# Moving two layer-0 modulation vectors from TensorE to VectorE dot products in the mix phase, with an earlier Silu of the conditioning rows and a ScalarE first convolution tap

A Trainium2 kernel in Tile, reviewed for correctness before it was run.

## The reference

~~~python
import jax
import jax.numpy as jnp
from jax import lax
import numpy as np
D_MODEL = 1024
BATCH = 1
SEQ = 256
DEPTH = 2
GRID_W = 64
CTX_LEN = 256
HEAD_DIM = 128
N_HEADS = D_MODEL // HEAD_DIM
N_KV_HEADS = N_HEADS // 4
Q_GROUP = N_HEADS // N_KV_HEADS
Q_BLOCK = 128
ATTN_SCALE = HEAD_DIM ** -0.5
ROPE_THETA = 10000.0
ROPE_PAIRS = HEAD_DIM // 4
CONV_WIDTH = 31
CONV_CH = D_MODEL
POOL_WINDOWS = (2, 4, 8, 16)
POOL_GROUPS = len(POOL_WINDOWS)
POOL_CH = D_MODEL
POOL_GROUP_CH = POOL_CH // POOL_GROUPS
N_BRANCH = 3
D_FF = 2816
FFN_CONV_WIDTH = 3
N_MOD = 6
ATTN_W = N_HEADS * HEAD_DIM
KV_W = N_KV_HEADS * HEAD_DIM
Q_END = ATTN_W
K_END = Q_END + KV_W
V_END = K_END + KV_W
CONV_END = V_END + 2 * CONV_CH
POOL_END = CONV_END + POOL_CH
D_IN = POOL_END + N_BRANCH * D_MODEL
DEEPNORM_ALPHA = (2 * DEPTH) ** 0.25
DEEPNORM_BETA = (8 * DEPTH) ** -0.25
LN_EPS = 1e-5
RMS_EPS = 1e-6
kernel_name = "hybrid_gated_parallel_diffusion_trunk"
def layer_norm(t, g, b):
    tf = t.astype(jnp.float32)
    mu = jnp.mean(tf, axis=-1, keepdims=True)
    var = jnp.mean(jnp.square(tf - mu), axis=-1, keepdims=True)
    return ((tf - mu) * lax.rsqrt(var + LN_EPS)).astype(t.dtype) * g + b
def rms_norm(t, g):
    tf = t.astype(jnp.float32)
    ms = jnp.mean(jnp.square(tf), axis=-1, keepdims=True)
    return (tf * lax.rsqrt(ms + RMS_EPS)).astype(t.dtype) * g
def ada_mod(cond, w, b, n):
    m = jax.nn.silu(cond) @ w[:, :n * D_MODEL] + b[:n * D_MODEL]
    return m.reshape(m.shape[:-1] + (n, D_MODEL))
def modulate(h, shift, scale):
    return h * (1.0 + scale) + shift
def axial_rope_tables(n_tokens):
    n_rows = n_tokens // GRID_W
    row = jnp.repeat(jnp.arange(n_rows, dtype=jnp.float32), GRID_W)
    col = jnp.tile(jnp.arange(GRID_W, dtype=jnp.float32), n_rows)
    inv_freq = ROPE_THETA ** (-jnp.arange(ROPE_PAIRS, dtype=jnp.float32) / ROPE_PAIRS)
    ang = jnp.stack([row, col], axis=-1)[..., None] * inv_freq
    return jnp.cos(ang), jnp.sin(ang)
def apply_rope(t, cos, sin):
    b, n, h, _ = t.shape
    tf = t.astype(jnp.float32).reshape(b, n, h, 2, 2, ROPE_PAIRS)
    t1, t2 = tf[..., 0, :], tf[..., 1, :]
    c = cos[None, :, None]
    s = sin[None, :, None]
    out = jnp.stack([t1 * c - t2 * s, t1 * s + t2 * c], axis=-2)
    return out.reshape(t.shape).astype(t.dtype)
def kv_heads(z_kv, k_gain):
    lead = z_kv.shape[:-1]
    k = rms_norm(z_kv[..., :KV_W].reshape(lead + (N_KV_HEADS, HEAD_DIM)), k_gain)
    v = z_kv[..., KV_W:].reshape(lead + (N_KV_HEADS, HEAD_DIM))
    return k, v
def qkv_heads(z, q_gain, k_gain):
    q = rms_norm(z[..., :Q_END].reshape(z.shape[:-1] + (N_HEADS, HEAD_DIM)), q_gain)
    k, v = kv_heads(z[..., Q_END:V_END], k_gain)
    return q, k, v
def latent_attention(q, k_lat, v_lat, k_ctx, v_ctx):
    b, n = q.shape[0], q.shape[1]
    k_all = jnp.concatenate([k_ctx, k_lat], axis=1)
    v_all = jnp.concatenate([v_ctx, v_lat], axis=1)
    n_blk = n // Q_BLOCK
    qb = jnp.moveaxis(q.reshape(b, n_blk, Q_BLOCK, N_KV_HEADS, Q_GROUP, HEAD_DIM), 1, 0)
    def block(qi):
        s = jnp.einsum('bqhgd,bkhd->bhgqk', qi, k_all, preferred_element_type=jnp.float32) * ATTN_SCALE
        p = jax.nn.softmax(s, axis=-1).astype(v_all.dtype)
        return jnp.einsum('bhgqk,bkhd->bqhgd', p, v_all)
    o = lax.map(block, qb)
    return jnp.moveaxis(o, 0, 1).reshape(b, n, ATTN_W)
def context_attention(q, k, v):
    b, n = q.shape[0], q.shape[1]
    qg = q.reshape(b, n, N_KV_HEADS, Q_GROUP, HEAD_DIM)
    s = jnp.einsum('bqhgd,bkhd->bhgqk', qg, k, preferred_element_type=jnp.float32) * ATTN_SCALE
    p = jax.nn.softmax(s, axis=-1).astype(v.dtype)
    return jnp.einsum('bhgqk,bkhd->bqhgd', p, v).reshape(b, n, ATTN_W)
def depthwise_conv(t, w, b):
    k = w.shape[0]
    y = lax.conv_general_dilated(
        t, w[:, None, :], window_strides=(1,), padding=[((k - 1) // 2, k // 2)],
        dimension_numbers=('NWC', 'WIO', 'NWC'), feature_group_count=t.shape[-1])
    return y + b
def conformer_conv(u, dw_w, dw_b, ln_g, ln_b, pw_w, pw_b):
    a, gt = jnp.split(u, 2, axis=-1)
    h = depthwise_conv(a * jax.nn.sigmoid(gt), dw_w, dw_b)
    h = jax.nn.silu(layer_norm(h, ln_g, ln_b))
    return h @ pw_w + pw_b
def multiscale_pool(u, pool_w, pool_scale):
    b, n, _ = u.shape
    uf = u.astype(jnp.float32)
    cs = jnp.pad(jnp.cumsum(uf, axis=1), ((0, 0), (1, 0), (0, 0)))
    t = jnp.arange(n)
    outs = []
    for g, w in enumerate(POOL_WINDOWS):
        lo = jnp.clip(t - w // 2, 0, n)
        hi = jnp.clip(t - w // 2 + w, 0, n)
        sl = slice(g * POOL_GROUP_CH, (g + 1) * POOL_GROUP_CH)
        seg = cs[:, :, sl]
        win_sum = jnp.take(seg, hi, axis=1) - jnp.take(seg, lo, axis=1)
        cnt = (hi - lo).astype(jnp.float32)[None, :, None]
        outs.append(win_sum / cnt - uf[:, :, sl])
    pooled = jnp.stack(outs, axis=2).astype(u.dtype)
    mixed = jnp.einsum('blgi,gio->blgo', pooled, pool_w)
    return mixed.reshape(b, n, POOL_CH) * pool_scale
def merge_branches(z, attn_o, conv_dw_w, conv_dw_b, conv_ln_g, conv_ln_b, conv_pw_w, conv_pw_b,
                   pool_w, pool_scale, w_out, b_out):
    conv_o = conformer_conv(z[..., V_END:CONV_END], conv_dw_w, conv_dw_b, conv_ln_g, conv_ln_b,
                            conv_pw_w, conv_pw_b)
    pool_o = multiscale_pool(z[..., CONV_END:POOL_END], pool_w, pool_scale)
    gates = jax.nn.sigmoid(z[..., POOL_END:].reshape(z.shape[:-1] + (N_BRANCH, D_MODEL)))
    m = gates[..., 0, :] * attn_o + gates[..., 1, :] * conv_o + gates[..., 2, :] * pool_o
    return m @ w_out + b_out
def conv_ffn(h, w_up, dw_w, dw_b, w_down):
    a, u = jnp.split(h @ w_up, 2, axis=-1)
    a = depthwise_conv(a, dw_w, dw_b)
    return (jax.nn.silu(a) * u) @ w_down
def setup_inputs(seed: int = 0) -> dict:
    key = jax.random.key(seed)
    ks = iter(jax.random.split(key, 32))
    def nrm(shape, scale):
        return jax.random.normal(next(ks), shape, jnp.float32) * scale
    L = DEPTH
    D = D_MODEL
    return {
        'x': nrm((BATCH, SEQ, D), 1.0),
        'c': nrm((BATCH, D), 1.0),
        'ctx': nrm((BATCH, CTX_LEN, D), 1.0),
        'c_ctx': nrm((D,), 1.0),
        'w_ada': nrm((L, D, N_MOD * D), 0.5 * D ** -0.5),
        'b_ada': nrm((L, N_MOD * D), 0.02),
        'w_in': nrm((L, D, D_IN), D ** -0.5),
        'b_in': nrm((L, D_IN), 0.02),
        'q_gain': 1.0 + nrm((L, HEAD_DIM), 0.02),
        'k_gain': 1.0 + nrm((L, HEAD_DIM), 0.02),
        'conv_dw_w': nrm((L, CONV_WIDTH, CONV_CH), CONV_WIDTH ** -0.5),
        'conv_dw_b': nrm((L, CONV_CH), 0.02),
        'conv_ln_g': 1.0 + nrm((L, CONV_CH), 0.02),
        'conv_ln_b': nrm((L, CONV_CH), 0.02),
        'conv_pw_w': nrm((L, CONV_CH, D), CONV_CH ** -0.5),
        'conv_pw_b': nrm((L, D), 0.02),
        'pool_w': nrm((L, POOL_GROUPS, POOL_GROUP_CH, POOL_GROUP_CH), POOL_GROUP_CH ** -0.5),
        'pool_scale': 1.0 + nrm((L, POOL_CH), 0.1),
        'w_out': nrm((L, D, D), DEEPNORM_BETA * D ** -0.5),
        'b_out': nrm((L, D), 0.02),
        'ln1_g': 1.0 + nrm((L, D), 0.02),
        'ln1_b': nrm((L, D), 0.02),
        'ln2_g': 1.0 + nrm((L, D), 0.02),
        'ln2_b': nrm((L, D), 0.02),
        'w_up': nrm((L, D, 2 * D_FF), D ** -0.5),
        'ffn_dw_w': nrm((L, FFN_CONV_WIDTH, D_FF), FFN_CONV_WIDTH ** -0.5),
        'ffn_dw_b': nrm((L, D_FF), 0.02),
        'w_down': nrm((L, D_FF, D), DEEPNORM_BETA * D_FF ** -0.5),
    }
def reference(x, c, ctx, c_ctx, w_ada, b_ada, w_in, b_in, q_gain, k_gain,
              conv_dw_w, conv_dw_b, conv_ln_g, conv_ln_b, conv_pw_w, conv_pw_b,
              pool_w, pool_scale, w_out, b_out, ln1_g, ln1_b, ln2_g, ln2_b,
              w_up, ffn_dw_w, ffn_dw_b, w_down):
    cos, sin = axial_rope_tables(x.shape[1])
    for l in range(DEPTH):
        last = l == DEPTH - 1
        def mix(z, attn_o):
            return merge_branches(z, attn_o, conv_dw_w[l], conv_dw_b[l], conv_ln_g[l], conv_ln_b[l],
                                  conv_pw_w[l], conv_pw_b[l], pool_w[l], pool_scale[l],
                                  w_out[l], b_out[l])
        def ffn(h):
            return conv_ffn(h, w_up[l], ffn_dw_w[l], ffn_dw_b[l], w_down[l])
        ml = ada_mod(c, w_ada[l], b_ada[l], N_MOD)[:, None]
        mc = ada_mod(c_ctx, w_ada[l], b_ada[l], 2 if last else N_MOD)
        hl = modulate(x, ml[..., 0, :], ml[..., 1, :])
        hc = modulate(ctx, mc[0], mc[1])
        zl = hl @ w_in[l] + b_in[l]
        q_l, k_l, v_l = qkv_heads(zl, q_gain[l], k_gain[l])
        q_l = apply_rope(q_l, cos, sin)
        k_l = apply_rope(k_l, cos, sin)
        if last:
            k_c, v_c = kv_heads(hc @ w_in[l][:, Q_END:V_END] + b_in[l][Q_END:V_END], k_gain[l])
        else:
            zc = hc @ w_in[l] + b_in[l]
            q_c, k_c, v_c = qkv_heads(zc, q_gain[l], k_gain[l])
        attn_l = latent_attention(q_l, k_l, v_l, k_c, v_c)
        x = layer_norm(DEEPNORM_ALPHA * x + ml[..., 2, :] * mix(zl, attn_l), ln1_g[l], ln1_b[l])
        x = layer_norm(DEEPNORM_ALPHA * x + ml[..., 5, :] * ffn(modulate(x, ml[..., 3, :], ml[..., 4, :])),
                       ln2_g[l], ln2_b[l])
        if not last:
            attn_c = context_attention(q_c, k_c, v_c)
            ctx = layer_norm(DEEPNORM_ALPHA * ctx + mc[2] * mix(zc, attn_c), ln1_g[l], ln1_b[l])
            ctx = layer_norm(DEEPNORM_ALPHA * ctx + mc[5] * ffn(modulate(ctx, mc[3], mc[4])),
                             ln2_g[l], ln2_b[l])
    return x
_drawn_inputs = setup_inputs
def setup_inputs(seed=0):
    import zlib
    import numpy as np
    out = dict(_drawn_inputs(seed))
    spreads = {}
    factors = {'ctx': 8.0,
     'c_ctx': 4.779,
     'b_ada': 5.272,
     'b_in': 8.0,
     'q_gain': 8.0,
     'k_gain': 8.0,
     'conv_dw_b': 8.0,
     'conv_ln_g': 53.038,
     'conv_ln_b': 49.801,
     'conv_pw_b': 37.945,
     'pool_scale': 7.399,
     'b_out': 22.359,
     'ffn_dw_b': 22.582}
    for name, (base, spread) in spreads.items():
        noise = np.random.default_rng([zlib.crc32(name.encode()), seed]).standard_normal(out[name].shape)
        drawn = base * np.exp(spread * noise) if base else spread * noise
        out[name] = jnp.asarray(drawn.astype(out[name].dtype))
    for name, factor in factors.items():
        out[name] = (out[name] * factor).astype(out[name].dtype)
    return out
~~~

## The kernel before

This version passed the check below.

Parts that the change does not touch are left out, as marked.

~~~python
from contextlib import ExitStack
import concourse.bass as bass
import concourse.tile as tile
from concourse import mybir
from concourse._compat import with_exitstack
F32 = mybir.dt.float32
F32R = mybir.dt.float32r
AF = mybir.ActivationFunctionType
ALU = mybir.AluOpType
AX = mybir.AxisListType
P = 128
DEPTH = 2
D = 1024
KT = 8
SEQ = 256
NTOK = 512
NH = 8
HD = 128
DFF = 2816
FT = 22
KTAPS = 31
Q_END, K_END, V_END = 1024, 1280, 1536
CONV_END, POOL_END = 3584, 4608
ALPHA = float((2 * DEPTH) ** 0.25)
LN_EPS = 1e-5
RMS_EPS = 1e-6
WINDOWS = (2, 4, 8, 16)
CH = 1024
NW = 5
NRAW = 5
NRAWT = 3
LA = 8
LA0 = 14
NCP = 6
NWARM = 16
LS = 3
NSLOT = 55
HOLD = 3
NFF = 3
S3 = (1, 0)
PV3 = (0, 0)
QLATE = 2
FLUSH = (13, 14)
LATER = 1
HEAD_AT = (0, 1, 2, 4, 5, 7, 9, 10)
MIX_AT = 4
GRP = 3
GATES = ((0, 2), (0, 5), (1, 2), (1, 5))
TAPS_LATER = 60
NTAPS = ((10, 6, 10, 1000), (12, 7, 11, 1000))
_VEC = [
    ("b_in", 60), ("b_ada", 48), ("dw_b", 8), ("cln_g", 8), ("cln_b", 8), ("pw_b", 8),
    ("pscale", 8), ("b_out", 8), ("ln1_g", 8), ("ln1_b", 8), ("ln2_g", 8), ("ln2_b", 8),
    ("fdw_b", 22), ("fdw_w", 66), ("dw_w", 248),
]
VOFF = {}
_o = 0
for _n, _w in _VEC:
    VOFF[_n] = _o
    _o += _w
NV = _o
_ADA = {(0, "mix"): ((0, 2), (0, 4), (0, 3)), (0, "up"): ((0, 5),), (1, "conv"): ((1, 2),), (1, "up"): ((1, 5),)}
_ADT = {(0, "up"): ((1, 1),), (0, "down"): ((1, 0), (1, 4), (1, 3))}
PRE = [("conv", 1, j, h) for j in range(8) for h in range(2)] + [("kv", 1, k) for k in range(4)]
PRE += [("q", 1, c, k) for c in range(2) for k in range(4)]
def _spread(main, extra):
    res, n = [], 0
    for i, x in enumerate(main):
        res.append(x)
        while n < len(extra) and n * len(main) < (i + 1) * len(extra):
            res.append(extra[n])
            n += 1
    return res
def weight_order(l):
    o = [("conv", l, j, h) for j in range(8) for h in range(2)]
    o += [("kv", l, k2) for k2 in range(4)]
    o += [("q", l, c, k2) for c in range(2) for k2 in range(4)]
    for n in range(16):
        b, i = (("g0", "g2", "pool")[n % 3], n // 3) if n < 12 else ("g1", n - 12)
        o += [(b, l, 2 * i), (b, l, 2 * i + 1)]
        if n >= MIX_AT and (n - MIX_AT) % 3 == 0 and n - MIX_AT < 12:
            o.append(("plw", l, (n - MIX_AT) // 3))
    o += [("pw", l, c) for c in range(8)]
    ada = {
        ph: [("ada", a, m, k) for a, m in _ADA.get((l, ph), ()) for k in range(KT)] for ph in ("mix", "conv", "up")
    }
    adt = {ph: [("adt", a, m, c) for a, m in _ADT.get((l, ph), ()) for c in range(KT)] for ph in ("up", "down")}
    o = o[:GRP] + ada["conv"] + _spread(o[GRP:], ada["mix"])
    o += [("wout", 0, h, p) for h in range(2) for p in range(4)] if l == 0 else [("wout", 1, k) for k in range(KT)]
    up = [("up", l, j, h) for j in range(FT) for h in range(2)]
    o += up[:GRP] + ada["up"] + _spread(up[GRP:], _spread([("pre",) + it for it in PRE if l == 0], adt["up"]))
    if l == 0:
        down = [("down", 0, h, p) for h in range(2) for p in range(FT // 2)]
        o += _spread(down[:-HOLD - 2], adt["down"]) + down[-HOLD - 2:]
    else:
        o += [("down", 1, k) for k in range(FT)]
    return o
def full_order():
    first = [[("ad0", 0, q, k) for k in range(KT)] for q in range(4)]
    xs = [[("x", 0, 2 * q), ("x", 0, 2 * q + 1)] for q in range(4)]
    o = weight_order(0)
    conv = [x for x in o if x[0] == "conv"][:NCP]
    res = first[0] + xs[0] + conv[:2] + first[1][:4] + conv[2:3] + first[1][4:] + conv[3:4] + xs[1]
    res += first[2][:4] + conv[4:5] + first[2][4:] + conv[5:6] + xs[2] + xs[3] + first[3]
    return res + [x for x in o if x not in conv] + weight_order(1)
ORDER = full_order()
def width(it):
    if it[0] in ("x", "pre"):
        return 0
    if it[0] in ("plw", "ad0"):
        return 512
    return 1024
OFFSET, _o = {}, 0
for _it in ORDER:
    OFFSET[_it] = _o
    _o += P * width(_it)
NWST = _o
OFFSET.update((("pre",) + it, OFFSET[it]) for it in PRE)
@with_exitstack
def trunk(ctx: ExitStack, tc: tile.TileContext, xT, xn, cT, crow, wst, vec, brow, grow, rows, bgate, rope, icnt, ident, out):
    nc = tc.nc
    V, A, G, PE, SP = nc.vector, nc.scalar, nc.gpsimd, nc.tensor, nc.sync
    const = ctx.enter_context(tc.tile_pool(name="const", bufs=1))
    wp = ctx.enter_context(tc.tile_pool(name="wp", bufs=NW))
    sp = ctx.enter_context(tc.tile_pool(name="sp", bufs=1))
    st = ctx.enter_context(tc.tile_pool(name="st", bufs=4))
    dp = ctx.enter_context(tc.tile_pool(name="dp", bufs=1, space=bass.MemoryType.DRAM))
    pmm = ctx.enter_context(tc.tile_pool(name="pmm", bufs=4, space=bass.MemoryType.PSUM))
    pax = ctx.enter_context(tc.tile_pool(name="pax", bufs=3, space=bass.MemoryType.PSUM))
    pad = ctx.enter_context(tc.tile_pool(name="pad", bufs=1, space=bass.MemoryType.PSUM))
# ... lines 131 to 134 left out
    def S(dt=F32, name="s"):
        return sp.tile([P, 512], dt, tag="s", name=uid(name), bufs=NSLOT)
# ... lines 137 to 148 left out
    def mmb():
        return pmm.tile([P, 512], F32, tag="mm", name=uid("mm"))
    def aux():
        return pax.tile([P, 512], F32, tag="ax", name=uid("ax"))
    def sm(w, name, bufs=None):
        return st.tile([P, w], F32, tag=f"sm_{name}", name=uid(name), bufs=bufs)
    ID = const.tile([P, P], F32, name="ID")
    ct = const.tile([P, KT, 2], F32, name="ct")
    A.dma_start(ct, cT.rearrange("p (k s) -> p k s", s=2))
    A.dma_start(ID, ident)
    vt = [const.tile([P, NV], F32, name=f"vt{l}") for l in range(DEPTH)]
    A.dma_start(vt[0], vec[0])
    ic = const.tile([P, 4, 2, 8], F32, name="ic")
    mhalf = const.tile([P, 4], F32, name="mhalf")
    V.memset(mhalf, -0.5)
    def col(l, name, j, n=1):
        o = VOFF[name] + j
        return vt[l][:, o:o + n]
    loads = []
    def load(dst, src, behind=True):
        i = SP.dma_start(dst, src).ins
        if behind and loads:
            tc.add_manual_dep(
# ... lines 172 to 179 left out
    only = []
    others = [i for i, it in enumerate(ORDER) if it[0] not in ("ada", "adt", "pre", "ad0", "x")]
    sides = [i for i, it in enumerate(ORDER) if it[0] in ("adt", "pre")]
    def side(i):
        return sides[0] - LA <= i <= sides[-1]
    scr = {}
    ahead = [([j for j in others if j > i] + [len(ORDER) - 1] * LS)[LS - 1] for i in range(len(ORDER))]
    def load_to(i):
        while nxt["load"] <= min(i, len(ORDER) - 1):
# ... lines 189 to 200 left out
            if it[0] == "pre":
                w = CH
            if it[0] == "ada" and it[3] == 0 and it[1:3] in GATES:
                bias_of[it[1:3]] = S(name="bg")
                load(bias_of[it[1:3]][:, :256], bgate[GATES.index(it[1:3])], False)
            if it[0] in ("adt", "pre") or (not side(nxt["load"]) and nxt["load"] % (NRAW + NRAWT) >= NRAW):
                t = wp.tile([P, CH], F32, tag="rawt", name=f"rawt{nxt['load']}", bufs=NRAWT)
            else:
                t = wp.tile([P, CH], F32, tag="raw", name=f"raw{nxt['load']}", bufs=NRAW)
            load(t[:, :w], wst[o:o + P * w].rearrange("(p c) -> p c", p=P), bool(strict) or it[0] == "adt")
            raw[it] = t
            nxt["load"] += 1
    def split_to(i):
        while nxt["split"] <= min(i, len(ORDER) - 1):
# ... lines 215 to 217 left out
            load_to(n)
            if it[0] in ("ada", "adt", "pre", "ad0", "x"):
                continue
            w = width(it)
            r = raw.pop(it)
            if strict and it == ("conv", 0, 2, 1):
                split[it] = tuple(tuple(S(F32R, "w") for _ in range(2)) for _ in range(2))
                for x, (hi, lo) in enumerate(zip(*split[it])):
# ... lines 226 to 229 left out
            hi = wp.tile([P, CH], F32R, tag="hi", name=f"hi{n}")
            lo = wp.tile([P, CH], F32R, tag="lo", name=f"lo{n}")
# ... lines 232 to 237 left out
    def take(it):
        while True:
# ... lines 240 to 242 left out
            split_to(i if strict or only else ahead[i])
            if ORDER[i][0] not in ("ada", "adt", "pre") and unfinished:
                unfinished[0][0] -= 1
                if not unfinished[0][0]:
                    unfinished.pop(0)[1]()
            if ORDER[i] == it:
                return raw.pop(it) if it[0] == "ad0" else split.pop(it)
            if ORDER[i][0] == "ada":
                ada(*ORDER[i][1:])
            elif ORDER[i][0] in ("adt", "pre"):
                due.append(ORDER[i])
    def take_ada():
        while ORDER[nxt["use"]][0] in ("ada", "adt", "pre"):
            i = nxt["use"]
            nxt["use"] += 1
            load_to(i + LA)
            if ORDER[i][0] == "ada":
                ada(*ORDER[i][1:])
            else:
                due.append(ORDER[i])
# ... lines 263 to 267 left out
    sc = const.tile([P, KT, 32], F32, name="sc")
    V.memset(sc, 0.0)
    A.activation(sc[:, :, 0:2], ct, AF.Silu)
    mods = {}
    ada_ps = {}
# ... lines 273 to 284 left out
    def ada(l, m, k):
        w = raw.pop(("ada", l, m, k))
        if k == 0:
            ada_ps[l, m] = pad.tile([P, 256], F32, tag="ad", name=uid("ad"))
# ... lines 289 to 293 left out
        if k == KT - 1:
            del ada_ps[l, m]
            row = sm(256, "adarow", bufs=1)
            if (l, m) in GATES:
                V.tensor_tensor(row, ps, bias_of.pop((l, m))[:, :256], op=ALU.add)
                gate_row[l, m] = dp.tile([2, D], F32, name=uid("grow"))
# ... lines 300 to 307 left out
    cb = const.tile([P, 2, D], F32, name="cb")
    prod = const.tile([P, D], F32, name="prod")
    def adt(l, m, c):
        w = raw.pop(("adt", l, m, c))
        n = 2 if l == 0 or m < 2 else 1
        if c == 0:
            mods[l, m] = const.tile([P, KT, 2], F32, name=f"mod{l}_{m}")
            if n == 1:
                G.memset(mods[l, m], 0.0)
        for s in range(n):
            tc.keep_in_program_order(V.tensor_tensor_reduce(
                prod, w, cb[:, s], 1.0, col(l, "b_ada", m * 8 + c), ALU.mult, ALU.add, mods[l, m][:, c, s:s + 1],
            ))
    def run_due(n):
        for _ in range(min(n, len(due))):
            it = due.pop(0)
            (adt if it[0] == "adt" else pre)(*it[1:])
    def pre(*it):
        r = raw.pop(("pre",) + it)
        hi = wp.tile([P, CH], F32R, tag="hi", name=uid("prehi"))
# ... lines 328 to 330 left out
        scr[it] = dp.tile([P, CH], F32, name=uid("scr"))
        load(scr[it], r, False)
    def ada_end(l, m, row):
# ... lines 334 to 336 left out
        mt = const.tile([P, KT, 2], F32, name=f"mod{l}_{m}")
# ... lines 338 to 391 left out
    class Norm:
        def __init__(self):
            self.nat, self.stats = {}, {}
        def feed(self, i, s, pair):
# ... lines 396 to 403 left out
            for tt in range(2):
                if (s, tt) not in self.stats:
                    self.stats[s, tt] = st.tile([P, 4, 6], F32, tag="bst", name=uid("bst"), bufs=5)
# ... lines 407 to 437 left out
    class Residual:
        def __init__(self, gates, res):
            self.gates, self.res, self.stats, self.mv = gates, res, {}, {}
        def evict(self, tt, h, ps):
# ... lines 442 to 444 left out
            if tt not in self.stats:
                self.stats[tt] = st.tile([P, 4, 6], F32, tag="bst", name=uid("bst"), bufs=5)
# ... lines 447 to 454 left out
        def norm(self, tt):
# ... lines 456 to 459 left out
            V.tensor_scalar(a, a, mv[:, 0:1], rs, op0=ALU.subtract, op1=ALU.mult)
            A.activation(b, b, AF.Identity, scale=rs, bias=nm)
        def back(self, i, s):
            a = aux()
# ... lines 464 to 470 left out
        def modulated(self, s, sA, sB, hs, T):
            for i in range(4):
                a = self.back(i, s)
                for c2 in range(2):
# ... lines 475 to 478 left out
                    src = a[:, half(c2)]
                    A.activation(hh[:, half(s)], src, AF.Identity, scale=sA[:, c, s:s + 1], bias=sB[:, c, s:s + 1])
                    t = ST(SEQ, name="h32")
                    V.tensor_scalar(
                        t[:, :SEQ], src, sA[:, c, s:s + 1], sB[:, c, s:s + 1], op0=ALU.mult, op1=ALU.add,
                    )
                    V.tensor_tensor(hl[:, half(s)], t[:, :SEQ], hh[:, half(s)].bitcast(F32), op=ALU.subtract)
        def scaled(self, tts, g, b):
            def one(x, h):
                tc.keep_in_program_order(V.scalar_tensor_tensor(x, x, ALPHA, g[h], op0=ALU.mult, op1=ALU.mult))
                tc.keep_in_program_order(V.tensor_tensor(x, x, b[h], op=ALU.add))
            return [lambda x=self.res[tt][h], h=h: one(x, h) for tt in tts for h in range(2)]
    def affine(l, name, shift, scale, tag):
        sA = const.tile([P, KT, 2], F32, name=f"sA{tag}")
        sB = const.tile([P, KT, 2], F32, name=f"sB{tag}")
        V.tensor_scalar(sA, scale, 1.0, None, op0=ALU.add)
        V.tensor_tensor(sB, sA, bc2(col(l, name + "_b", 0, 8)), op=ALU.mult)
        V.tensor_tensor(sB, sB, shift, op=ALU.add)
        V.tensor_tensor(sA, sA, bc2(col(l, name + "_g", 0, 8)), op=ALU.mult)
        return sA, sB
    def gate_tiles(l, m):
        return [row_tiles(gate_row[l, m][s:s + 1, :], "gate") for s in range(1 if l else 2)]
    def token_products(l, kind, src, r, between, after):
# ... lines 502 to 504 left out
        if l == 0:
            for h in range(2):
# ... lines 507 to 509 left out
                for p in range(n):
                    w = take(its[p])
                    for tt in range(4):
                        for x in range(2):
                            mm(pss[tt], 2 * p + x, tt, w, x * 512)
                    run_due(2)
                ws = [take(it) for it in its[n:]]
                for tt in range(4):
# ... lines 518 to 541 left out
    for m in range(2):
        mods[0, m] = const.tile([P, KT, 2], F32, name=f"mod0_{m}")
    one_p = const.tile([P, KT, 2], F32, name="one_p")
# ... lines 545 to 547 left out
    def ad0(q, ks):
        for k in ks:
            w = take(("ad0", 0, q, k))
            if k == 0:
                ad0_ps[q] = pad.tile([P, 256], F32, tag="ad", name=uid("ad"))
            for j in range(4):
                pin(PE.matmul(
                    ad0_ps[q][32 * j:32 * j + 32, :P], sc[:, k, :], w[:, j * P:(j + 1) * P], start=(k == 0), stop=(k == KT - 1),
                ))
    def ad0_end(q):
# ... lines 558 to 562 left out
        for m in (1, 0):
            o = 64 * (1 - m)
            pin(V.tensor_tensor(
                mods[0, m][:, hk, :], pt[:, o:o + 64].rearrange("p (j x) -> p j x", j=2)[:, :, 0:2],
                col(0, "b_ada", m * 8 + 2 * q, 2).unsqueeze(2).to_broadcast([P, 2, 2]), op=ALU.add,
            ))
        pin(V.tensor_scalar(one_p[:, hk, :], mods[0, 1][:, hk, :], 1.0, None, op0=ALU.add))
    def scaled(q):
        for k in (2 * q, 2 * q + 1):
            hi, h32, lo = S(F32R, name="hi"), S(name="h32"), S(F32R, name="xlo")
            for s in range(2):
                sh, sl = mods[0, 0][:, k, s:s + 1], one_p[:, k, s:s + 1]
                pin(A.activation(hi[:, half(s)], xr[k][:, half(s)], AF.Identity, scale=sl, bias=sh))
                pin(V.tensor_scalar(h32[:, half(s)], xr[k][:, half(s)], sl, sh, op0=ALU.mult, op1=ALU.add))
            pin(V.tensor_tensor(lo, h32, hi.bitcast(F32), op=ALU.subtract))
            hT.append((hi, lo))
    def conv_take(*ns):
        for n in ns:
            it = ("conv", 0, n // 2, n % 2)
            convpre[it] = take(it), mmb() if n < 4 else aux()
    def conv_mm(q, *ns):
        mm_by_k([convpre["conv", 0, n // 2, n % 2] for n in ns], hT, (2 * q, 2 * q + 1), NTOK)
    ad0(0, range(8))
    ad0_end(0)
# ... lines 587 to 612 left out
    conv_mm(2, 0, 1, 2, 3)
    ad0(3, range(8))
    conv_mm(2, 4)
    ad0_end(3)
    scaled(3)
    conv_mm(2, 5)
    conv_mm(3, *range(NCP))
    strict.clear()
    xres = None
    later = []
    for l in range(DEPTH):
        last = l == DEPTH - 1
        ns = 1 if last else 2
        T = ns * SEQ
        nt = T // P
        mixctx = ExitStack()
        mp = mixctx.enter_context(tc.tile_pool(name=f"mix{l}", bufs=1))
        bg = []
        def run_bg(phase):
            with tc.high_priority(offset=-TAPS_LATER):
                for _ in range(min(NTAPS[l][phase], len(bg))):
                    bg.pop(0)()
        gl, H = {}, {}
        cln = Norm()
        def taps(j):
            def first():
                H[j] = ST(T, name="H")
                V.tensor_scalar(
                    H[j][:, :T], gl[j][:, :T], col(l, "dw_w", 15 * 8 + j), col(l, "dw_b", j), op0=ALU.mult, op1=ALU.add,
                )
            def tap(k):
                d = k - 15
                a, b = max(0, -d), min(SEQ, SEQ - d)
                h, g = v3(H[j], ns), v3(gl[j], ns)
                V.scalar_tensor_tensor(
                    h[:, :, a:b], g[:, :, a + d:b + d], col(l, "dw_w", k * 8 + j), h[:, :, a:b], op0=ALU.mult, op1=ALU.add,
                )
            fs = [first]
            for k in range(KTAPS):
                if k != 15:
                    fs.append(lambda k=k: tap(k))
            return fs
        def cfeed(j):
            for s in range(ns):
                cln.feed(j // 2, s, (H[j - 1], H[j]))
        if l == 1:
            convpre = {it: (w, mmb()) for it, (w, _) in convpre.items()}
            mm_by_k(convpre.values(), hT, range(KT), T)
        for j in range(8):
            pa, pg = (
                convpre[it][1] if it in convpre else mmB(take(it), hT, T) for it in (("conv", l, j, 0), ("conv", l, j, 1))
            )
            sg = ST(T, name="sg")
            A.activation(sg[:, :T], pg[:, :T], AF.Sigmoid, bias=col(l, "b_in", 12 + 8 + j))
            gl[j] = ST(T, name="gl")
            V.scalar_tensor_tensor(
                gl[j][:, :T], pa[:, :T], col(l, "b_in", 12 + j), sg[:, :T], op0=ALU.add, op1=ALU.mult,
            )
            if j % 2:
                for f0, f1 in zip(taps(j - 1), taps(j)):
                    bg += [f0, f1]
                bg.append(lambda j=j: cfeed(j))
            run_bg(0)
            if j == 3:
                gr = mp.tile([P, 4, P], F32, name="gr")
                load(gr, grow[l:l + 1, :].to_broadcast([P, 512]).rearrange("p (a d) -> p a d", a=4))
                rt = S(name="rt").rearrange("p (a t d) -> p a t d", a=2, t=2)
                load(rt, rope.rearrange("p (a t d) -> p a t d", a=2, t=2))
                gc = mp.tile([P, 2, 2, 2, P], F32, name="gc")
                for a in range(2):
                    for b in range(2):
                        G.tensor_tensor(
                            gc[:, a, b], rt[:, b], gr[:, 2 * a + b:2 * a + b + 1, :].to_broadcast([P, 2, P]), op=ALU.mult,
                        )
                if l == 0:
                    load(vt[1], vec[1])
                    load(ic, icnt.to_broadcast([P, 64]).rearrange("p (g e t) -> p g e t", g=4, e=2))
                    load(cb, crow.to_broadcast([P, 2 * D]).rearrange("p (s d) -> p s d", s=2))
            if j == LATER:
                while later:
                    later.pop(0)()
        def natural(its, boff, nts):
            bq = mp.tile([P, 512], F32, tag="bq", name=uid("bq"), bufs=1)
            load(bq, brow[l:l + 1, boff:boff + 512].to_broadcast([P, 512]))
            pss = [mmb() for _ in range(nts)]
            for k2, it in enumerate(its):
                w = take(it)
                for tt in range(nts):
                    mm3(
                        pss[tt],
                        [(part(hT[2 * k2 + x], tt * P, (tt + 1) * P), part(w, x * 512, (x + 1) * 512)) for x in range(2)],
                        first=(k2 == 0), last=(k2 == 3),
                    )
            return pss, bq
        def squares(sb, n, bufs=None):
            sq = S(name="sq")
            ss = sm(4, "ss")
            for i in range(n):
                A.activation(sq[:, i * HD:(i + 1) * HD], sb[:, i * HD:(i + 1) * HD], AF.Square, accum_out=ss[:, i:i + 1])
            return ss
        def rotate(x, cg, sgn, o):
            b = S(name="rotb")
            b4 = b.rearrange("p (a h d) -> p a h d", a=2, h=2)
            if len(x.shape) == 3:
                b4 = b.rearrange("p (h d) -> p h d", h=4)
            lo, hi = (slice(None),) * (len(x.shape) - 1) + (slice(0, 64),), (slice(None),) * (len(x.shape) - 1) + (slice(64, P),)
            G.tensor_tensor(b4[lo], x[hi], sgn[lo], op=ALU.mult)
            G.tensor_tensor(b4[hi], x[lo], sgn[hi], op=ALU.mult)
            V.tensor_tensor(o, x, cg, op=ALU.mult)
            V.tensor_tensor(o, o, b4, op=ALU.add)
        kT = []
        pss, bq = natural([("kv", l, k2) for k2 in range(4)], 1024, 4)
        knat, vnat = [S(name="nat") for _ in range(2)], [S(name="nat") for _ in range(2)]
        for tt, ps in enumerate(pss):
            for d, n in enumerate((knat, vnat)):
                V.tensor_tensor(
                    n[tt // 2][:, (tt % 2) * 256:(tt % 2 + 1) * 256], ps[:, d * 256:(d + 1) * 256],
                    bq[:, d * 256:(d + 1) * 256], op=ALU.add,
                )
        krot = []
        for tp in range(2):
            ss = squares(knat[tp], 4)
            rs = sm(4, "krs")
            V.tensor_scalar(ss, ss, 1.0 / HD, RMS_EPS, op0=ALU.mult, op1=ALU.add)
            G.tensor_tensor(rs, ss, mhalf, op=ALU.pow)
            kn = S(name="kn")
            for i in range(4):
                A.activation(kn[:, i * HD:(i + 1) * HD], knat[tp][:, i * HD:(i + 1) * HD], AF.Copy, scale=rs[:, i:i + 1])
            o = S(name="rot")
            if tp == 0:
# ... lines 743 to 762 left out
        def queries(c):
            pss, bq = natural([("q", l, c, k2) for k2 in range(4)], 512 * c, nt)
            qrot = []
            for t, ps in enumerate(pss):
                qn = S(name="nat")
                V.tensor_tensor(qn, ps, bq, op=ALU.add)
                ss = squares(qn, 4)
                r = sm(4, "rq", bufs=9)
                V.tensor_scalar(ss, ss, HD * RMS_EPS, None, op0=ALU.add)
                G.tensor_tensor(r, ss, mhalf, op=ALU.pow)
                rq[c, t] = r
# ... lines 774 to 800 left out
        def softmax(p, ps_s, r):
            mx, nb, rs, ri = sm(1, "mx"), sm(1, "nb"), sm(1, "rs"), sm(1, "ri")
            V.tensor_reduce(mx, ps_s, axis=AX.X, op=ALU.max, negate=True)
            V.tensor_tensor(nb, mx, r, op=ALU.mult)
            A.activation(p, ps_s, AF.Exp, scale=r, bias=nb, accum_out=rs)
            V.reciprocal(ri, rs)
            A.activation(p, p, AF.Copy, scale=ri)
        def attn_probs(h):
            kv = h // 4
# ... lines 810 to 852 left out
        def gates(b, c):
            ps = mmB(take((f"g{b}", l, c)), hT, T)
            g = ST(T, name=f"g{b}")
            A.activation(g[:, :T], ps[:, :T], AF.Sigmoid, bias=col(l, "b_in", 36 + 8 * b + c))
            gate[b, c] = g
        def madd(c, src):
            V.tensor_tensor(mt[c][:, :T], mt[c][:, :T], src[:, :T], op=ALU.add)
        def pooled(g):
            w = 2 << g
            res = []
            for c2 in range(2):
                ps = mmB(take(("pool", l, 2 * g + c2)), hT, T)
                u = mp.tile([P, 2, 272], F32, tag="pu", name=uid("pu"), bufs=2)
                V.memset(u[:, :ns, 0:8], 0.0)
                V.memset(u[:, :ns, 264:272], 0.0)
                A.activation(u[:, :ns, 8:264], v3(ps, ns), AF.Identity, bias=col(l, "b_in", 28 + 2 * g + c2))
                cur = u
                for lev in range(g + 1):
                    a = 1 << lev
                    nx = mp.tile([P, 2, 272], F32, tag="pl", name=uid("pl"), bufs=3)
                    lo, hi = a, 272 - (a if lev else 0)
                    sh0, sh1 = (-1, 0) if lev == 0 else (-a // 2, a // 2)
                    V.tensor_tensor(
                        nx[:, :ns, lo:hi], cur[:, :ns, lo + sh0:hi + sh0], cur[:, :ns, lo + sh1:hi + sh1], op=ALU.add,
                    )
                    cur = nx
# ... lines 879 to 889 left out
        def mixed(g, pl):
            w = take(("plw", l, g))
            for c2 in range(2):
# ... lines 893 to 896 left out
                    [(part(w, k * 256 + c2 * P, k * 256 + c2 * P + P), part(pl[k], 0, T)) for k in range(2)],
                )
                t = ST(T, name="mx")
                V.scalar_tensor_tensor(
                    t[:, :T], ps[:, :T], col(l, "pscale", c), gate.pop((2, c))[:, :T], op0=ALU.mult, op1=ALU.mult,
                )
                madd(c, t)
        state, pls = {}, {}
        for n in range(16):
            if pend:
                q_transpose(*pend.pop(0))
            i, b = (n // 3, (0, 2, "pool")[n % 3]) if n < 12 else (n - 12, 1)
            if b == "pool":
                pls[i] = pooled(i)
            else:
                gates(b, 2 * i)
                gates(b, 2 * i + 1)
            for h in range(NH):
                at = HEAD_AT[h]
                if n == at + 2:
                    attn_out(h, state.pop(h))
                elif n == at + 1:
                    state[h] = attn_turn(state[h])
                elif n == at:
                    state[h] = attn_probs(h)
            if n >= MIX_AT and (n - MIX_AT) % 3 == 0 and n - MIX_AT < 12:
                mixed((n - MIX_AT) // 3, pls.pop((n - MIX_AT) // 3))
            run_bg(2 if n < FLUSH[l] else 3)
        for s in range(ns):
            cln.norm(s)
        cT_ = []
        for i in range(4):
            a = [cln.back(i, s) for s in range(ns)]
            for c2 in range(2):
                c = 2 * i + c2
                hi, sf = ST(T, F32R, "ch"), ST(T, name="cs")
                for t in (hi, sf):
                    for s in range(ns):
                        A.activation(
                            t[:, half(s)], a[s][:, half(c2)], AF.Silu, scale=col(l, "cln_g", c), bias=col(l, "cln_b", c),
                        )
                cT_.append((hi, lo_of(sf, hi, T, "c")))
        if l == 0:
            A.activation(cb, cb, AF.Silu)
        mT = []
        if l == 0:
            xres = [[], [], [], []]
        its = [(take(("pw", l, c)), mmb()) for c in range(GRP)]
        mm_by_k(its, cT_, range(KT), T)
        todo = []
        if l == 1:
            gates, ob = gate_tiles(l, 2), param_row(l, 0)
            g, b = param_row(0, 3), param_row(0, 4)
        for c in range(8):
            ps = its[c][1] if c < GRP else mmB(take(("pw", l, c)), cT_, T)
            if l == 0:
                xres[c // 2].append(S(name="x"))
                load(xres[c // 2][-1], xn[c // 2 * P:(c // 2 + 1) * P, c % 2 * 512:(c % 2 + 1) * 512], False)
            t = ST(T, name="pwo")
            V.scalar_tensor_tensor(
                t[:, :T], ps[:, :T], col(l, "pw_b", c), gate.pop((1, c))[:, :T], op0=ALU.add, op1=ALU.mult,
            )
            madd(c, t)
            mT.append(hilo(mt[c], T, "m"))
            if l == 1 and c == GRP:
                for h in range(2):
                    V.tensor_tensor(ob[h], gates[0][h], ob[h], op=ALU.mult)
                    V.scalar_tensor_tensor(b[h], b[h], ALPHA, ob[h], op0=ALU.mult, op1=ALU.add)
                todo = r.scaled((0, 1), g, b)
            elif todo:
                todo.pop(0)()
        mixctx.close()
        if l == 0:
            gates, ob = gate_tiles(l, 2), param_row(l, 0)
            for s in range(2):
                for h in range(2):
                    t = S(name="gb")
                    V.tensor_tensor(t, gates[s][h], ob[h], op=ALU.mult)
                    for tt in (2 * s, 2 * s + 1):
                        x = xres[tt][h]
                        V.scalar_tensor_tensor(x, x, ALPHA, t, op0=ALU.mult, op1=ALU.add)
        else:
            assert not todo
# ... lines 980 to 983 left out
        hs = {}
        up = [(j, h) for j in range(2) for h in range(2)][:GRP]
        if ns == 2:
            token_products(l, "wout", mT, r, lambda: None, None)
            only.append(1)
            r.modulated(0, *aff, hs, T)
            ws = [take(("up", l, j, h)) for j, h in up]
            take_ada()
            its = [(w, mmb()) for w in ws]
            hT2 = [hs[k] for k in range(KT)]
            mm_by_k(its, hT2, range(KT), T, 0)
            r.modulated(1, *aff, hs, T)
            split_on()
            mm_by_k(its, hT2, range(KT), T, 1)
        else:
            token_products(l, "wout", mT, r, None, r.norm)
            only.append(1)
            ws = [take(("up", l, j, h)) for j, h in up]
            take_ada()
            r.modulated(0, *aff, hs, T)
            split_on()
            hT2 = [hs[k] for k in range(KT)]
            its = [(w, mmb()) for w in ws]
            mm_by_k(its, hT2, range(KT), T)
        upps = {x: ps for x, (_, ps) in zip(up, its)}
        g, b = param_row(l, 1), param_row(l, 2)
        todo = [lambda h=h: V.tensor_scalar(b[h], b[h], ALPHA, None, op0=ALU.mult) for h in range(2)]
        todo += r.scaled(range(nt), g, b)
        ffctx = ExitStack()
        fp = ffctx.enter_context(tc.tile_pool(name=f"ff{l}", bufs=1))
        act = {}
        for j in range(FT):
            pa = upps.get((j, 0)) or mmB(take(("up", l, j, 0)), hT2, T)
            pu = upps.get((j, 1)) or mmB(take(("up", l, j, 1)), hT2, T)
            acc = fp.tile([P, 512], F32, tag="acc", name=uid("acc"), bufs=3)
            A.activation(
                acc[:, :T], pa[:, :T], AF.Identity, scale=col(l, "fdw_w", FT + j), bias=col(l, "fdw_b", j),
            )
            a3, p3 = v3(acc, ns), v3(pa, ns)
            V.scalar_tensor_tensor(
                a3[:, :, 1:], p3[:, :, :-1], col(l, "fdw_w", j), a3[:, :, 1:], op0=ALU.mult, op1=ALU.add,
            )
            V.scalar_tensor_tensor(
                a3[:, :, :-1], p3[:, :, 1:], col(l, "fdw_w", 2 * FT + j), a3[:, :, :-1], op0=ALU.mult, op1=ALU.add,
            )
            run_due(1)
            if j >= 2 and todo:
                todo.pop(0)()
            A.activation(acc[:, :T], acc[:, :T], AF.Silu)
            V.tensor_tensor(acc[:, :T], acc[:, :T], pu[:, :T], op=ALU.mult)
            if j < NFF and not last:
                hi = fp.tile([P, 512], F32R, tag="ah", name=uid("ah"), bufs=NFF)
                lo = fp.tile([P, 512], F32R, tag="al", name=uid("al"), bufs=NFF)
# ... lines 1037 to 1040 left out
            act[j] = (hi, lo)
            run_due(2)
        r = Residual(gate_tiles(l, 5), xres)
        acts = [act[j] for j in range(FT)]
        if not last:
            hs = {}
            def between():
                pass
            token_products(l, "down", acts, r, between, None)
            run_due(len(due))
            aff = affine(l, "ln2", mods[1, 0], mods[1, 1], "n")
            convpre = {}
            only.append(1)
            for j in range(GRP):
                it = ("conv", 1, j // 2, j % 2)
                convpre[it] = take(it), None
            take_ada()
            r.modulated(0, *aff, hs, NTOK)
            split_on()
            hT = [hs[k] for k in range(KT)]
            later.append(lambda r=r, aff=aff, hs=hs: r.modulated(1, *aff, hs, NTOK))
        else:
            g, b = param_row(1, 3), param_row(1, 4)
            def finish(tt):
                mv, rs = r.moments(tt)
                for h in range(2):
                    t, o = S(name="tg"), S(name="o")
                    V.scalar_tensor_tensor(t, xres[tt][h], mv[:, 0:1], g[h], op0=ALU.subtract, op1=ALU.mult)
                    V.scalar_tensor_tensor(o, t, rs, b[h], op0=ALU.mult, op1=ALU.add)
                    (SP, A)[h].dma_start(out[tt * P:(tt + 1) * P, h * 512:(h + 1) * 512], o)
            token_products(l, "down", acts, r, None, finish)
        ffctx.close()
def _tiles(w):
# ... lines 1074 to 1076 left out
def _lay_out(inp):
# ... lines 1078 to 1082 left out
    x = np.concatenate([a["x"][0], a["ctx"][0]], axis=0)
    xT = np.ascontiguousarray(x.T.reshape(KT, P, NTOK))
    c2 = np.stack([a["c"][0], a["c_ctx"]], axis=1)
    cT = np.ascontiguousarray(c2.reshape(KT, P, 2).transpose(1, 0, 2)).reshape(P, 2 * KT)
    wst = []
    for it in ORDER:
# ... lines 1089 to 1091 left out
        if kind == "ad0":
            w = a["w_ada"][l][P * it[3]:P * (it[3] + 1)]
            w = np.concatenate([w[:, D * m + 256 * it[2]:D * m + 256 * (it[2] + 1)] for m in (1, 0)], axis=1)
        elif kind == "ada":
            w = a["w_ada"][l][P * it[3]:P * (it[3] + 1), D * it[2]:D * (it[2] + 1)]
        elif kind == "adt":
            w = np.ascontiguousarray(a["w_ada"][l][:, D * it[2] + P * it[3]:D * it[2] + P * (it[3] + 1)].T)
        elif kind == "plw":
            w = a["pool_w"][l, it[2]]
        elif kind == "pw":
            w = a["conv_pw_w"][l][:, P * it[2]:P * (it[2] + 1)]
        elif kind in ("wout", "down"):
            w = a["w_out" if kind == "wout" else "w_down"][l]
            w = w[256 * it[3]:256 * (it[3] + 1), 512 * it[2]:512 * (it[2] + 1)] if l == 0 else w[P * it[2]:P * (it[2] + 1)]
        elif kind == "up":
            o = it[3] * DFF + it[2] * P
            w = a["w_up"][l][:, o:o + P]
        else:
# ... lines 1110 to 1113 left out
            else:
                o = {"conv": V_END, "pool": CONV_END, "g0": POOL_END, "g1": POOL_END + D, "g2": POOL_END + 2 * D}[kind]
                o += it[2] * P + (it[3] * D if kind == "conv" else 0)
                w = win[:, o:o + P]
        wst.append(_tiles(w).reshape(-1))
    def cols(v):
        return np.ascontiguousarray(v.reshape(-1, P).T)
    names = {
        "b_ada": "b_ada", "dw_b": "conv_dw_b", "cln_g": "conv_ln_g", "cln_b": "conv_ln_b", "pw_b": "conv_pw_b",
        "pscale": "pool_scale", "b_out": "b_out", "ln1_g": "ln1_g", "ln1_b": "ln1_b", "ln2_g": "ln2_g",
        "ln2_b": "ln2_b", "fdw_b": "ffn_dw_b", "fdw_w": "ffn_dw_w", "dw_w": "conv_dw_w", "b_in": "b_in",
# ... lines 1125 to 1143 left out
    C = np.concatenate([co, co], axis=1)
# ... lines 1145 to 1154 left out
def kernel(**inputs):
# ... lines 1156 to 1160 left out
    for name, arr in _lay_out(inputs).items():
        arr = np.ascontiguousarray(arr)
        arrays[f"in_{name}"] = arr
        args.append(nc.dram_tensor(f"in_{name}", arr.shape, mybir.dt.from_np(arr.dtype), kind="ExternalInput").ap())
    args.append(nc.dram_tensor("out_x", (SEQ, D), F32, kind="ExternalOutput").ap())
# ... lines 1166 to 1170 left out
~~~

## The change

The layer-0 FFN shift and scale, modulations 3 and 4, stop going through small matmuls on TensorE. They become VectorE multiply-reduces against the broadcast conditioning rows `cb`, with their 16 weight tiles streamed among the query, gate, pool and pointwise weights and consumed two per mix trip. `cb` therefore goes through Silu during the conv phase instead of just before the pointwise product. The first depthwise tap moves to ScalarE to make room on VectorE.

~~~diff
--- before.py
+++ after.py
@@ -58,10 +58,10 @@
 for _n, _w in _VEC:
     VOFF[_n] = _o
     _o += _w
 NV = _o
-_ADA = {(0, "mix"): ((0, 2), (0, 4), (0, 3)), (0, "up"): ((0, 5),), (1, "conv"): ((1, 2),), (1, "up"): ((1, 5),)}
-_ADT = {(0, "up"): ((1, 1),), (0, "down"): ((1, 0), (1, 4), (1, 3))}
+_ADA = {(0, "mix"): ((0, 2),), (0, "up"): ((0, 5),), (1, "conv"): ((1, 2),), (1, "up"): ((1, 5),)}
+_ADT = {(0, "mix"): ((0, 4), (0, 3)), (0, "up"): ((1, 1),), (0, "down"): ((1, 0), (1, 4), (1, 3))}
 PRE = [("conv", 1, j, h) for j in range(8) for h in range(2)] + [("kv", 1, k) for k in range(4)]
 PRE += [("q", 1, c, k) for c in range(2) for k in range(4)]
 def _spread(main, extra):
     res, n = [], 0
@@ -83,10 +83,10 @@
     o += [("pw", l, c) for c in range(8)]
     ada = {
         ph: [("ada", a, m, k) for a, m in _ADA.get((l, ph), ()) for k in range(KT)] for ph in ("mix", "conv", "up")
     }
-    adt = {ph: [("adt", a, m, c) for a, m in _ADT.get((l, ph), ()) for c in range(KT)] for ph in ("up", "down")}
-    o = o[:GRP] + ada["conv"] + _spread(o[GRP:], ada["mix"])
+    adt = {ph: [("adt", a, m, c) for a, m in _ADT.get((l, ph), ()) for c in range(KT)] for ph in ("mix", "up", "down")}
+    o = o[:GRP] + ada["conv"] + o[GRP:20] + _spread(o[20:], _spread(ada["mix"], adt["mix"]) if l == 0 else [])
     o += [("wout", 0, h, p) for h in range(2) for p in range(4)] if l == 0 else [("wout", 1, k) for k in range(KT)]
     up = [("up", l, j, h) for j in range(FT) for h in range(2)]
     o += up[:GRP] + ada["up"] + _spread(up[GRP:], _spread([("pre",) + it for it in PRE if l == 0], adt["up"]))
     if l == 0:
@@ -636,10 +636,10 @@
         cln = Norm()
         def taps(j):
             def first():
                 H[j] = ST(T, name="H")
-                V.tensor_scalar(
-                    H[j][:, :T], gl[j][:, :T], col(l, "dw_w", 15 * 8 + j), col(l, "dw_b", j), op0=ALU.mult, op1=ALU.add,
+                A.activation(
+                    H[j][:, :T], gl[j][:, :T], AF.Identity, scale=col(l, "dw_w", 15 * 8 + j), bias=col(l, "dw_b", j),
                 )
             def tap(k):
                 d = k - 15
                 a, b = max(0, -d), min(SEQ, SEQ - d)
@@ -687,8 +687,10 @@
                 if l == 0:
                     load(vt[1], vec[1])
                     load(ic, icnt.to_broadcast([P, 64]).rearrange("p (g e t) -> p g e t", g=4, e=2))
                     load(cb, crow.to_broadcast([P, 2 * D]).rearrange("p (s d) -> p s d", s=2))
+            if l == 0 and j == 6:
+                A.activation(cb, cb, AF.Silu)
             if j == LATER:
                 while later:
                     later.pop(0)()
         def natural(its, boff, nts):
@@ -920,8 +922,9 @@
                 elif n == at:
                     state[h] = attn_probs(h)
             if n >= MIX_AT and (n - MIX_AT) % 3 == 0 and n - MIX_AT < 12:
                 mixed((n - MIX_AT) // 3, pls.pop((n - MIX_AT) // 3))
+            run_due(2)
             run_bg(2 if n < FLUSH[l] else 3)
         for s in range(ns):
             cln.norm(s)
         cT_ = []
@@ -935,10 +938,8 @@
                         A.activation(
                             t[:, half(s)], a[s][:, half(c2)], AF.Silu, scale=col(l, "cln_g", c), bias=col(l, "cln_b", c),
                         )
                 cT_.append((hi, lo_of(sf, hi, T, "c")))
-        if l == 0:
-            A.activation(cb, cb, AF.Silu)
         mT = []
         if l == 0:
             xres = [[], [], [], []]
         its = [(take(("pw", l, c)), mmb()) for c in range(GRP)]
~~~

## The check

The check is the build for the chip, then a run in the instruction-level simulator with its race detector on. The run must end, and the outputs must be finite and agree with the reference within bounds. The ways it can end:

A. it passes
B. a data race: two accesses to the same memory (SBUF, PSUM or DRAM) that nothing orders, a PSUM bank conflict among them
C. a semaphore race: a wait that different increments can meet, or an increment or clear that is not ordered with a wait and can change what the wait sees
D. deadlock or hang: instructions wait on each other for ever, whether the build finds the cycle, the simulator stops, or the run times out
E. NaN or inf turns up in an output or on the way
F. wrong values: finite, but they differ from the reference by more than the check allows
G. a read of memory that was never written or still holds another tile's data, or an access out of bounds
H. the build refuses the kernel: no space, an operand or instruction that the hardware rules do not allow, or a check of the builder such as low-precision accumulation
I. the chip stops the program with an error

## The review, before the run

**Order and draining of the new `adt` items (least trusted).**
For layer 0, `o[20:]` holds 52 items: 8 q, 32 gate/pool, 4 plw and 8 pw. The extras are 24: each `ada` tile is followed by two `adt` tiles. `_spread` puts extra n behind main item floor(13n/6).

- Main items 42 and 43 belong to trip n=15, and pw 0..7 are items 44..51.
- Extra 19, `adt` number 12, sits behind item 41. It enters `due` during trip 15, and that trip's `run_due(2)` runs it.
- Extra 20, `("adt",0,3,5)`, sits behind item 43. It is reached only when pw 0 is taken, after the loop.
- Extras 22 and 23, `("adt",0,3,6)` and `("adt",0,3,7)`, sit behind items 47 and 49, inside the pw takes.

No `run_due` is shown between the mix loop and the output projection. The three tiles therefore stay in `due` until `run_due(2)` inside `token_products(l, "wout", ...)`.

The consumer comes earlier. `r.modulated(0, *aff, hs, T)` follows `token_products` directly, and no visible line between `hs = {}` and that call builds `aff`. It must come from the four omitted lines after `assert not todo`, by `affine` on modulations 3 and 4.

`affine` reads the whole shift tile: `V.tensor_tensor(sB, sB, shift, op=ALU.add)`. At that point in program order, `mods[0, 3][:, 5:8, :]` has no writer. Tile orders the late `tensor_tensor_reduce` writes behind the read, so they cannot repair it.

In the old version `ada` ran inside `take`, and its last item preceded pw 6. The down phase shows the needed flush: `run_due(len(due))` directly before its `affine`. The change adds no such flush here.

The tile lives in the `const` pool and only its first five channel columns are written, so the rest is the simulator's NaN fill. It reaches `sB` for channel blocks 5 to 7, then the `bias=sB[...]` of `modulated`, then all of the FFN. `mods[0, 4]` is complete (`adt` 0..7), and `mods[0, 3]` exists by then, so there is no KeyError first.

**Raw slots.**
`sides[0]` is now in the query phase, so ordinary weights use only the five `raw` buffers from there on, as they already did in the up phase. Before the first `run_due`, four `adt` loads have been traced into three `rawt` slots. The fourth waits for `adt` 0. Later weight loads pass `behind=False` and need not wait for it. The third `bq` load is traced after only three `adt` loads. No cycle found.

**S slots.**
`bias_of[(0, 2)]` was released around the queries. It is now held until `ada` k=7, reached when pw 2 is taken, so one of 55 slots is occupied through the busiest phase. The omitted attention code prevents an exact count, so a build deadlock remains possible.

**PSUM.**
The single `ad` bank is held longer by modulation 2, but no other `ad` tile is wanted in that span. Safe.

**`cb`.**
It is loaded at j=3, put through Silu once at j=6, and the old Silu is removed. The first `adt` comes after the conv and kv items. RAW tracking orders all three. Safe.

**Layout.**
The `adt` branch transposes `w_ada[l]` for any layer, and `n = 2 if l == 0` covers both streams. `prod` reuse is on one engine and tracked. Safe.

**First tap.**
The Trainium skill's "ScalarE: Activation LUTs" gives func(scale * in + bias) in fp32 with per-partition operands. Identity with `scale=col(...)` and `bias=col(...)` matches the old multiply-add. Safe.

**Gate row.**
`gate_row[0, 2]` is finished by the take of pw 2, before `gate_tiles(l, 2)`. Safe.

Only a `run_due` hidden in the four omitted lines would rescue this version, and nothing before the change would have needed one there. The fault is a never-written read, most likely to surface as NaN.

Chances: A 13%, B 1%, C 1%, D 11%, E 46%, G 22%, F 3%, H 2%, I 1%.
Forecast: E

## The result

The version read memory that it had not written, or went out of bounds.

~~~text
RuntimeError: Attempt to read data for sbuf tensor mod0_3_3322 (id: 598) accessed memory that's partially uninitialized
~~~

## The repair

A later version passed the same check. Against the failing version:

~~~diff
--- before.py
+++ after.py
@@ -953,18 +953,19 @@
             if l == 0:
                 xres[c // 2].append(S(name="x"))
                 load(xres[c // 2][-1], xn[c // 2 * P:(c // 2 + 1) * P, c % 2 * 512:(c % 2 + 1) * 512], False)
             t = ST(T, name="pwo")
             V.scalar_tensor_tensor(
                 t[:, :T], ps[:, :T], col(l, "pw_b", c), gate.pop((1, c))[:, :T], op0=ALU.add, op1=ALU.mult,
             )
             madd(c, t)
             mT.append(hilo(mt[c], T, "m"))
+            run_due(len(due))
             if l == 1 and c == GRP:
                 for h in range(2):
                     V.tensor_tensor(ob[h], gates[0][h], ob[h], op=ALU.mult)
                     V.scalar_tensor_tensor(b[h], b[h], ALPHA, ob[h], op0=ALU.mult, op1=ALU.add)
                 todo = r.scaled((0, 1), g, b)
             elif todo:
                 todo.pop(0)()
         mixctx.close()
         if l == 0:
~~~

## Why

**The fault.** The change moves modulations 3 and 4 of layer 0 from `_ADA` to `_ADT`. This changes when they are computed. `take` runs an `ada` item on the spot with `ada(*ORDER[i][1:])`, but for an `adt` item it only does `due.append(ORDER[i])`. The work happens at a later `run_due`. The change adds one drain, `run_due(2)` in the 16-trip mix loop. Its new spread also places items behind `pw` tiles, which are taken after that loop.

**The arithmetic.** For layer 0, `o[20:]` has 8 + 32 + 4 + 8 = 52 items: q, gate/pool, plw and pw. There are 24 extras, two `adt` after each `ada`. `_spread` puts extra n behind item floor(13n/6). Items 42 and 43 belong to mix trip n=15, and items 44 to 51 are pw 0 to 7.

- Extra 19 is `("adt", 0, 3, 4)`, behind item 41. It is reached in trip 15 and run by that trip's `run_due(2)`.
- Extra 20 is `("adt", 0, 3, 5)`, behind item 43. It is reached at the take of pw 0.
- Extras 22 and 23 are `("adt", 0, 3, 6)` and `("adt", 0, 3, 7)`, behind pw 3 and pw 5. They are reached at the takes of pw 4 and pw 6.

No printed `run_due` lies between the mix loop and `token_products(l, "wout", ...)`. Blocks 0 to 4 of `mods[0, 3]` are therefore written and blocks 5 to 7 are still queued: 10 of 16 values per partition. The `G.memset` of the tile runs only for `n == 1`, and here `n` is 2.

`affine` reads the whole shift tile in `V.tensor_tensor(sB, sB, shift, op=ALU.add)`. The late writes of the three blocks, two for each block, come after that read in program order, so Tile's dependencies hold them behind it. This gives "sbuf tensor mod0_3_3322 (id: 598) accessed memory that's partially uninitialized". The name says which modulation it is, and "partially" fits 10 of 16.

**The repair.** One line, `run_due(len(due))` after `mT.append(...)` in the pw loop, empties the queue on each trip. Block 5 runs at c=0, block 6 at c=4 and block 7 at c=6, since the drains of those trips follow the takes that queue them. All eight blocks then precede the code after the loop. The down phase already has the same drain directly before its `affine`. This is a cure: the missing writes now come before the read, and nothing is merely filled to quiet the check. In layer 1 the line does nothing, because that layer has no `adt` or `pre` items.

The repaired version is the failing one plus this line, and it passes. The first tap on ScalarE, the early Silu of `cb`, the longer hold on the `bias_of` slot and the raw-buffer traffic are therefore cleared for this check.

**Not settled.** The message does not name the reading instruction. That the reader is the layer-0 `affine`, called before `token_products` from the lines left out after `assert not todo`, is inferred from the tile's name and from the place where the repair works.

## On a chip

By the code, a chip would be harmed too: the read precedes the writes of the three blocks, so the FFN shift for channels 640 to 1023 of both streams would be whatever bytes lay in that tile, most likely giving wrong output with no error. No chip run is shown, and nothing shown says what those bytes would hold.

## The review in hindsight

The review named the cause, the tile and the exact missing blocks, but chose E where the result was G. The run agrees with its count of extras 20, 22 and 23 against the last mix trip: the message names the tile and says that it was partly unwritten, but it does not name the blocks.

The step that went wrong is: "It reaches `sB` for channel blocks 5 to 7". This assumed that the read would be let through and that the fill would travel on as a value. The read itself comes before any arithmetic on the NaN, and the simulator refused it there because part of the tile had not yet been written.

The review's own words, "a never-written read", already describe case G. The question was how the fault fails first, and the earliest event in its chain was the read in `affine`. Its doubt over the S slots (D at 11%) was left open for lack of the attention code. The repaired version's pass closes it for this check.

## What to carry to other kernels

When work moves from running at once to a queue drained later, list for each consumer the last item queued and the last drain before it, with real indices. A drain inside a loop does not cover items that are queued by takes after that loop. Check that a drain that is full, or that reaches that item, stands between the last take that queues a part of the result and any instruction that reads that part. When a tile is read with some columns unwritten, the simulator can stop at that read, as it did here, before any NaN is seen.
